# A change to a kernel

A Trainium2 kernel in raw Bass. Each change is traced through the code before it is run; then its result is given, and at the end why.

## The inputs

From the reference program:

~~~python
D_MODEL = 1024
BATCH = 1
SEQ = 256
DEPTH = 1
HEAD_DIM = 64
BRANCH_WIDTH = D_MODEL // 2
N_BRANCHES = 4
N_HEADS = BRANCH_WIDTH // HEAD_DIM
SSM_HEADS = N_HEADS
SSM_GROUPS = 2
SSM_STATE = 128
SSM_CONV = 4
SSM_CHUNK = 256
SSM_BC = SSM_GROUPS * SSM_STATE
SSM_CONV_DIM = BRANCH_WIDTH + 2 * SSM_BC
MOBA_BLOCK = 256
MOBA_TOPK = 3
MOBA_Q_CHUNK = 64
FOX_Q_BLOCK = 128
SWA_WINDOW = 128
SWA_KV_HEADS = 2
REL_BUCKETS = 32
REL_MAX_EXACT = REL_BUCKETS // 2
REL_MAX_DISTANCE = 1024
N_BIAS_HEADS = 2 * N_HEADS
D_FF = 256 * math.ceil(8 * D_MODEL / 3 / 256)
NORM_EPS = 1e-6
SPLIT_SIZES = (
    BRANCH_WIDTH,
    SSM_CONV_DIM,
    SSM_HEADS,
    3 * BRANCH_WIDTH,
    3 * BRANCH_WIDTH,
    N_HEADS,
    BRANCH_WIDTH,
    2 * SWA_KV_HEADS * HEAD_DIM,
    N_BRANCHES * D_MODEL,
)
D_IN_PROJ = sum(SPLIT_SIZES)
SPLIT_POINTS = [int(v) for v in np.cumsum(SPLIT_SIZES)[:-1]]
CHUNK = 64
Q_BLOCK = 128
N_MIX_HEADS = D_MODEL // HEAD_DIM
RWKV_DECAY_LORA = 64
def setup_inputs(seed=0):
    out = dict(first_inputs(seed))
    for name, value in second_inputs(seed + 1).items():
        if name != "x":
            out[name + "_2"] = value
    return out
def setup_inputs(seed=0):
    import zlib
    import numpy as np
    out = dict(_drawn_inputs(seed))
    spreads = {}
    factors = {'conv_b': 3.3,
     'sinks': 2.795,
     'rwkv_w2_2': 6.622,
     'rwkv_a0_2': 4.159,
     'rwkv_k_k_2': 118.866,
     'rwkv_k_a_2': 3.15,
     'rwkv_gn_g_2': 15.496,
     'rwkv_gn_b_2': 39.949,
     'mla_q_norm_g_2': 8.0,
     'mla_kv_norm_g_2': 8.0,
     'mla_q_qk_g_2': 8.0,
     'mla_k_qk_g_2': 8.0,
     'gdn_o_norm_g_2': 13.124,
     'ln_ffn_g_2': 3.564,
     'rwkv_r_k_2': 4.069}
    for name, (base, spread) in spreads.items():
        noise = np.random.default_rng([zlib.crc32(name.encode()), seed]).standard_normal(out[name].shape)
        drawn = base * np.exp(spread * noise) if base else spread * noise
        out[name] = jnp.asarray(drawn.astype(out[name].dtype))
    for name, factor in factors.items():
        out[name] = (out[name] * factor).astype(out[name].dtype)
    return out
~~~

## The kernel

This version passes the check below. Parts that the changes do not touch are left out, as marked.

~~~python
from contextlib import ExitStack
import concourse.bass as bass
from concourse import mybir
F32 = mybir.dt.float32
F32R = mybir.dt.float32r
I32 = mybir.dt.int32
ALU = mybir.AluOpType
ACT = mybir.ActivationFunctionType
AX_X = mybir.AxisListType.X
P = 128
S = 256
TT = S // P
D = 1024
KD = D // P
# ... lines 15 to 41 left out
JOBS = [("in1", i, j) for i in range(11) for j in range(2)]
# ... lines 43 to 49 left out
JOB_AT = {j: k for k, j in enumerate(JOBS)}
SPLIT_IN2 = 3
SPLIT = ("in1", "branch", "out1", "ffn1", "down1", "out2", "ffn2", "down2")
# ... lines 53 to 55 left out
_first = PIECES.index(("out2", 0, 0))
PIECES[_first:_first + 4] = [("out2", i, j) for j in range(2) for i in range(2)]
PIECE_AT = {p: k for k, p in enumerate(PIECES)}
# ... lines 59 to 67 left out
CONSTS = [("ident", 128), ("causal", 256), ("ssd_mask", 384), ("mla_mask", 256), ("ones", 256)]
# ... lines 69 to 79 left out
UNITS = [(b, h) for b in (2, 0, 1, 3) for h in range(NH)]
# ... lines 81 to 86 left out
TOKEN_CHUNKS = [("in1", 5), ("in1", 9), ("in1", 10), ("out1", 0), ("out1", 1), ("out2", 0), ("out2", 1)]
# ... lines 88 to 91 left out
def ring(names, banks, start=0):
    return [(name, banks[(start + k) % len(banks)]) for k, name in enumerate(names)]
HIGH = [4, 5, 6, 7]
ALL8 = [4, 5, 6, 7, 0, 1, 2, 3]
FILLS = norm_fills(0) + [(("table",), 4)]
FILLS += [(("dt_T",), 5), (("xs_T", 0), 6), (("xs_T", 1), 7), (("cb", 0), 4), (("cb", 1), 5)]
FILLS += [(("y_T", i, b), 4 + 2 * (i % 2) + b) for i in range(4) for b in range(2)]
FILLS += [(("mix_T", b), 4 + b) for b in range(4)]
FILLS += norm_fills(1) + [(("down1", b), 4 + b) for b in range(4)]
# ... lines 101 to 110 stand in the diff
PLACES = sorted((matrix(c, h), c, h) for c in range(2) for h in range(RH))
BETWEEN = {("rw", 1): [("av", 0), ("av", 1)], ("rw", 2): [("gq_r", 0), ("gq_r", 1)], ("rw", 3): [("gk_r", 0), ("gk_r", 1)],
           ("rw", 4): [("decay", g) for g in range(3)], ("rw", 5): [("beta", 0), ("beta", 1)],
           ("rw", 6): [("g_e",), ("g_k",)] + [("gkk", g) for both in HALVES for g in both],
           ("gd", 1): [("st",), ("gqk", 0), ("gqk", 1)], ("gd", 2): [("sa", 1), ("gqk", 2), ("gqk", 3)],
           ("gd", 3): [("gn_mean", 0), ("gn_mean", 1), ("gqk", 4), ("gqk", 5)]}
AFTER = {("gd", 1): [("r1", 0), ("r1", 1)], ("gd", 2): [("y", 0), ("y", 1)],
         ("gd", 3): [("gv_T", 0), ("gv_T", 1), ("gk_T",), ("gn_ss",)], ("gd", 4): [("gn_r", 0), ("gn_r", 1)]}
def inverse_fills(fam):
    out = []
    for lv in range(1, LEVELS):
        out += [(fam, "p", lv, g) for g in range(3)] + BETWEEN.get((fam, lv), [])
        out += [(fam, "t" if lv < LEVELS - 1 else "tt", lv, g) for g in range(3)] + AFTER.get((fam, lv), [])
# ... lines 124 to 130 stand in the diff
FILL_USES = []
_seen = [0] * 8
for _name, _b in FILLS:
    FILL_USES.append(_seen[_b])
    _seen[_b] += 1
def build(nc, x, weights, params, params2, consts, tables, rel_bias, norm_final, positions, table_dram, out):
    with ExitStack() as ctx:
# ... lines 138 to 140 left out
        def sem(name):
            if name not in sems:
                sems[name] = ctx.enter_context(nc.semaphore(name))
            return sems[name]
# ... lines 145 to 153 left out
        HN = placed("HN", [P, TT, D])
        HT = placed("HT", [P, KD, S])
        PRM = sb("PRM", [P, NP1])
        CST = sb("CST", [P, NC])
        NF = sb("NF", [P, D])
# ... lines 159 to 161 left out
        STAT = sb("STAT", [P, 64])
# ... lines 163 to 169 left out
        OVER_HT, OVER_HN = over("OVER_HT", "HT", 0, [KD, S]), over("OVER_HN", "HN", 0, [KD, S])
        FIRST_HIGH, FIRST_LOW = over("FIRST_HIGH", "BIAS", 0, [KD, S]), over("FIRST_LOW", "BIAS", KD * S, [KD, S])
        IN2_HIGH, IN2_LOW = over("IN2_HIGH", "ARENA", 11008, [KD, S]), over("IN2_LOW", "ARENA", 13056, [KD, S])
# ... lines 173 to 184 left out
        def area(at, *shape):
            n = 1
            for v in shape:
                n *= v
            a = ARENA[:, at:at + n]
            if len(shape) == 2:
                a = a.rearrange("p (a b) -> p a b", a=shape[0])
            return a
# ... lines 193 to 209 left out
        ident = cst("ident")
# ... lines 211 to 231 left out
        STG = area(22784, 2, 512)
# ... lines 233 to 235 left out
        A3, KK, GM, BON, GG, LW, G3, E3, T3 = [area(2816 + 768 * i, 3, S) for i in range(9)]
        GZ = area(9728, 12, S)
        GQ, GK, GV, GGT = [GZ[:, 3 * i:3 * i + 3, :] for i in range(4)]
# ... lines 239 to 255 left out
        GROWS = HN[0:HD, 0, 768:1024]
# ... lines 257 to 268 left out
        YM = NF[:, 0:512].rearrange("p (t w) -> p t w", t=TT)
        YT2 = HT
# ... lines 271 to 274 left out
        def job_bank(job):
            return BK[JOB_AT[job] % 4]
# ... lines 277 to 279 left out
        def fill_out(ins, name):
            ins.then_inc(sem(f"fill_out{FILLS[FILL_AT[name]][1]}"), 1)
        def wait_fill_out(eng, name):
            f = FILL_AT[name]
            eng.wait_ge(sem(f"fill_out{FILLS[f][1]}"), FILL_USES[f] + 1)
        def job_arrived(eng, job):
            eng.wait_ge(sem("jobs_written"), JOB_AT[job] + 1)
            return job_bank(job)
        def job_out(ins, job):
            ins.then_inc(sem(f"job_out{JOB_AT[job] % 4}"), 1)
        def wait_job_out(eng, job):
            j = JOB_AT[job]
            eng.wait_ge(sem(f"job_out{j % 4}"), j // 4 + 1)
# ... lines 293 to 313 left out
        def wait_piece_used(eng, k):
# ... lines 315 to 317 left out
            elif kind in ("ffn1", "ffn2", "in1", "in2"):
                eng.wait_ge(sem("jobs_written"), JOB_AT[kind, i, j] + 1)
            elif kind == "branch":
                eng.wait_ge(sem("jobs_written"), JOB_AT[kind, i, 2 * j + 1] + 1)
            elif kind in ("out1", "out2"):
                eng.wait_ge(sem("jobs_written"), JOB_AT[kind, i, 1] + 1)
# ... lines 324 to 333 left out
        def wait_gate_piece_used(eng, p):
            i, j = GATE_PIECES[p]
            if j == 3:
                eng.wait_ge(sem("jobs_written"), JOB_AT["gate", i, 1] + 1)
# ... lines 338 to 342 left out
        NU = len(UNITS)
        block = ctx.enter_context(nc.Block())
        @block.sync
        def _(sp):
            for k, (kind, i, width) in enumerate(CHUNKS):
                if k >= NRING:
# ... lines 349 to 351 left out
                    else:
                        sp.wait_ge(sem("jobs_written"), max(JOB_AT[j] for j in JOBS if j[:2] == (was, n)) + 1)
# ... lines 354 to 366 left out
        SPARE = STAT[:, 62:63]
# ... lines 368 to 375 left out
        SMALL = [STAT[:, 52 + i:53 + i] for i in range(2)]
# ... lines 377 to 382 left out
        def _(pe):
# ... lines 384 to 390 left out
            def open_fill(name):
                f = state["fill"]
                assert FILLS[f][0] == name, (FILLS[f], name)
                b = FILLS[f][1]
                if FILL_USES[f]:
                    pe.wait_ge(sem(f"fill_out{b}"), FILL_USES[f])
                return BK[b]
# ... lines 398 to 403 left out
            def close_fill(ins):
                state["fill"] += 1
                ins.then_inc(sem("fills_written"), 1)
            def open_job(job):
                j = state["job"]
                assert JOBS[j] == job, (JOBS[j], job)
                if j >= 4:
                    pe.wait_ge(sem(f"job_out{j % 4}"), j // 4)
                return BK[j % 4]
            def close_job(ins):
                state["job"] += 1
                ins.then_inc(sem("jobs_written"), 1)
            def chunk(kind, i, k, n):
                slot, turn = weight_slots(kind, i)
                pe.wait_ge(sem(f"weights_in{slot}"), 16 * turn)
                return rings[slot][:, 0:k * n].rearrange("p (k n) -> p k n", k=k)
            def product_f(o, w, a, n=P):
                for k in range(KD):
                    wait_operand(k)
                    ins = pe.matmul(o, w[:, k, a:a + n], HT[:, k, :], start=(k == 0), stop=(k == KD - 1))
                return ins
# ... lines 425 to 462 left out
            def f_job(kind, i, j):
                w = chunk(kind, i, KD, 4 * P)
                o = open_job((kind, i, j))
                for t in range(2):
                    ins = product_f(o[:, t * S:(t + 1) * S], w, (2 * j + t) * P)
                close_job(ins)
# ... lines 469 to 620 left out
            def branch_T(i):
                if i == 0:
                    pe.wait_ge(sem("ya_ready"), 2)
                    pe.wait_ge(sem("heads_done"), NU)
# ... lines 625 to 647 left out
            def down(kind, high, low, nk, ready, fills):
                o = [bank_of((fills, b)) for b in range(4)]
                for b in range(4):
                    f = FILL_AT[fills, b]
                    pe.wait_ge(sem(f"fill_out{FILLS[f][1]}"), FILL_USES[f])
# ... lines 653 to 755 left out
            for k in range(KD):
                for t, pb in enumerate((0, 32)):
                    ins = pe.matmul(o[pb:pb + RH, 0:S], w[:, k, 384 + RH * t:384 + RH * (t + 1)], HT[:, k, :],
                                    start=(k == 0), stop=(k == KD - 1))
            close_job(ins)
            pe.wait_ge(sem("mla_qk_ready"), 1)
            for n, src in enumerate((QM, KM)):
                for b in range(2):
                    o = open_fill(("mla_T", 2 * n + b))
                    for j in range(2):
                        for tt in range(TT):
                            ins = pe.transpose(o[0:QK, j * S + tt * P:j * S + (tt + 1) * P],
                                               src[:, tt * MH + 2 * b + j, :], ident)
                    close_fill(ins)
            for b in range(4):
                wait_fill_out(pe, ("mla_T", b))
            w = chunk("in2", 4, KD, 512)
            for u in range(NU, NU + MH + 1):
                if u < NU + MH:
                    scores(u)
                if u > NU:
                    probs_T(u - 1)
                if u < NU + MH:
                    j, t = divmod(u - NU, 2)
                    o = open_job(("in2", 4, j)) if t == 0 else job_bank(("in2", 4, j))
                    ins = product_f(o[:, t * S:(t + 1) * S], w, (u - NU) * P)
                    if t:
                        close_job(ins)
                if u > NU:
                    values(u - 1)
            pe.wait_ge(sem("heads_done"), NU + MH)
# ... lines 787 to 800 left out
            pe.wait_ge(sem("selectors_by_act"), 1)
            close_fill(row_sums(open_fill(("kk_ss",))[:, 0:P], T3))
            f_job("in2", 5, 0)
# ... lines 804 to 812 stand in the diff
            close_fill(row_sums(o[:, P:2 * P], GSQ[1]))
            pe.wait_ge(sem("rw_factors"), 1)
            pe.wait_ge(sem("factors_by_pool"), 1)
            for name, src in ((("b_T",), A3), (("k_T",), K3)):
                o = open_fill(name)
                for t in range(3):
                    ins = pe.transpose(o[:, t * P:(t + 1) * P], src[:, t, 0:P], ident)
                close_fill(ins)
            for c in range(2):
                o = open_fill(("v_T", c))
# ... lines 823 to 836 stand in the diff
                for gs in HALVES:
                    banks = open_halves((kind, gs[0]), (kind, gs[1]))
                    yield [(o, n, *PLACES[2 * g + n]) for n in range(2) for o, g in zip(banks, gs)]
            for spots in head_pairs("by_b"):
                for o, n, m, c, h in spots:
                    pb, t = place(h)
                    pe.matmul(o[:, n * S:n * S + P], A3[pb:pb + HD, t, c * P:(c + 1) * P],
                              R3[pb:pb + HD, t, c * P:(c + 1) * P], start=True, stop=True)
                for q in range(2):
                    for o, n, m, c, h in spots:
                        pb, t = place(h)
                        a = c * P + q * HD
                        ins = pe.matmul(o[q * HD:(q + 1) * HD, n * S + P:(n + 1) * S], A3[pb:pb + HD, t, a:a + HD],
# ... lines 850 to 855 stand in the diff
                    pb, t = place(h)
                    ins = pe.matmul(o[:, n * S:(n + 1) * S].rearrange("p (q w) -> p q w", q=2),
                                    K3[pb:pb + HD, t, c * P:(c + 1) * P],
                                    both[pb:pb + HD, :, t * S + c * P:t * S + (c + 1) * P], start=True, stop=True)
                    if n == 1:
                        close_fill(ins)
            def removed_values():
                for g in range(6):
                    wait_fill_out(pe, ("by_k", g))
                for c in range(2):
                    wait_fill_out(pe, ("v_T", c))
                for c in range(2):
                    o = open_fill(("av", c))
# ... lines 869 to 876 left out
            def solve(name, fam, rhs, c):
                o = open_fill(name)
# ... lines 879 to 925 left out
            def rwkv_between(lv):
                if lv == 1:
                    removed_values()
                elif lv == 2:
                    pe.wait_ge(sem("norm_rows"), 2)
# ... lines 931 to 959 left out
            def delta_between(lv):
                if lv == 1:
                    wait_fill_out(pe, ("sa", 0))
# ... lines 963 to 981 left out
            def delta_after(lv):
# ... lines 983 to 985 left out
                elif lv == 2:
                    wait_fill_out(pe, ("sa", 1))
# ... lines 988 to 1002 left out
                elif lv == 4:
                    pe.wait_ge(sem("norm_rows"), 3)
# ... lines 1005 to 1046 left out
            def wait_inverse(fam):
                for g in range(3):
                    wait_fill_out(pe, (fam, "tt", LEVELS - 1, g))
                pe.wait_ge(sem("halves_zeroed"), 3 if fam == "rw" else 6)
            inverse("rw", rwkv_between)
            wait_inverse("rw")
# ... lines 1053 to 1056 left out
            wait_inverse("gd")
# ... lines 1058 to 1060 left out
            for b in range(4):
                pe.wait_ge(sem(f"fill_out{b}"), sum(bank == b for _, bank in FILLS))
            def out2(dc, tt, ks):
# ... lines 1064 to 1077 left out
            out2(0, 0, (0, 1))
            wait_fill_out(pe, ("du", 0))
            o = open_fill(("gst",))
# ... lines 1081 to 1086 left out
            out2(0, 0, (2, 3))
            wait_fill_out(pe, ("gst",))
            carried("gr1", lambda t: GKE[:, t, :])
            out2(0, 1, (0, 1))
            wait_fill_out(pe, ("gr1", 0))
            wait_fill_out(pe, ("gr1", 1))
            solve(("du", 1), "gd", GVT, 1)
            out2(0, 1, (2, 3))
# ... lines 1095 to 1098 left out
            out2(1, 0, range(4))
            pe.wait_ge(sem("o_squares"), 2)
            close_fill(row_sums(open_fill(("o_ss",))[:, 0:P], GQ))
            out2(1, 1, range(4))
            pe.wait_ge(sem("norm_rows"), 4)
            spread_rows([("o_r", 0), ("o_r", 1)], KROWS)
            for k in range(4, KD):
                for tt in range(TT):
                    out2(0, tt, (k,))
            for tt in range(TT):
                out2(1, tt, range(4, KD))
# ... lines 1110 to 1121 left out
            m = n - 8
            return ("in2", 4 + m // 4, (m % 4) // 2), m % 2, GZ[:, m, :]
        STAGED = {job: n for n, job in enumerate(
# ... lines 1125 to 1130 stand in the diff
                act.dma_start(X[:, tt, :], x[0, tt * P:(tt + 1) * P, :]).then_inc(sem(f"x{tt}_in"), 16)
            act.dma_start(CST[:, 0:P], consts[:, 0:P]).then_inc(sem("params_in"), 16)
            act.dma_start(PRM[:, :], params).then_inc(sem("params_in"), 16)
# ... lines 1134 to 1141 left out
            def warm_root():
                act.activation(SPARE, SMALL[0], ACT.Sqrt)
            def half_squares(m, tt, dc):
# ... lines 1145 to 1150 left out
                else:
                    wait_job_out(act, ("out1" if m == 1 else "out2", dc, tt))
# ... lines 1153 to 1162 left out
            def token_root(m, tt):
# ... lines 1164 to 1168 left out
                else:
                    act.activation(RMS[:, tt:tt + 1], SUMSQ[:, tt:tt + 1], ACT.Sqrt, bias=SMALL[0], scale=1.0 / D)\
                        .then_inc(sem("token_roots"), 1)
            def scale_second(m):
                act.wait_ge(sem("token_scales"), 2 * TOKEN_NORMS[m] + 2)
                src, scale = (HN, TWO_SCALES[:, 1, 1:2]) if m == 2 else (X, RSTD[:, 1:2])
                act.activation(HN[:, 1, 512:D], src[:, 1, 512:D], ACT.Copy, scale=scale).then_inc(sem("hn1_second"), 1)
            def split_high(k):
# ... lines 1177 to 1187 left out
                elif k >= 2 and kind != "out2":
                    wait_piece_used(act, k - 2)
                act.activation(piece_parts(k)[0], piece_source(k), ACT.Copy).then_inc(sem("pieces_high"), 1)
            def norm_gains(n):
                gain = [prm("norm_mix", 0, 8), prm("norm_ffn", 0, 8), prm("ln_mix", 0, 8), prm("ln_ffn", 0, 8)][n]
                high = (FIRST_HIGH, OVER_HT, IN2_HIGH, OVER_HT)[n]
                for b in range(4):
                    o = fill_arrived(act, ("norm", n, b))
                    for j in range(2):
                        k = 2 * b + j
                        ins = act.activation(high[:, k, :], o[:, j * S:(j + 1) * S], ACT.Copy, scale=gain[:, k:k + 1])
                    ins.then_inc(sem("operand_high"), 1)
            def stage(job, reader):
                o = job_arrived(act, job)
                n = len(stage_readers)
# ... lines 1203 to 1209 stand in the diff
                if p >= len(GATE_PIECES):
                    return
                slot, turn = weight_slots("gate", GATE_PIECES[p][0])
# ... lines 1213 to 1216 left out
                act.activation(high, src, ACT.Copy).then_inc(sem("gate_high"), 1)
            def conv_tap(n, release=True):
                job, half, _ = conv_tile(n)
                w, bias = conv_weights(n)
                if n < 8 and half == 0:
                    split_high(2 * job[1] + job[2] + 2)
                o = stage(job, ("conv_sum", min(n + 2, 17))) if half == 0 else job_bank(job)
                if n >= 2:
                    act.wait_ge(sem("conv_done"), n - 1)
                src = o[:, half * S:(half + 1) * S]
                if n < 8:
                    ins = act.activation(ACC[:, n % 2, :], src, ACT.Identity, bias=bias, scale=w[3])
                else:
                    ins = act.activation(ACC[:, n % 2, :], src, ACT.Copy, scale=w[3])
                ins.then_inc(sem("conv_tap"), 1)
                if half and release:
                    act.wait_ge(sem("conv_tap"), n + 1)
                    act.sem_inc(sem(f"job_out{JOB_AT[job] % 4}"), 1)
            def conv_tanh(n):
                act.wait_ge(sem("conv_sum"), n + 1)
                act.activation(TH[:, n % 2, :], ACC[:, n % 2, :], ACT.Tanh).then_inc(sem("conv_tanh"), 1)
            def convs(first, last):
                for n in range(first, last):
                    conv_tap(n)
                    if n > first:
                        conv_tanh(n - 1)
                conv_tanh(last - 1)
            def take(job, dst, scale=1.0):
                o = job_arrived(act, job)
                job_out(act.activation(dst, o[:, :], ACT.Copy, scale=scale), job)
            def take_fill(name, dst, n, scale=1.0, rows=P):
                o = fill_arrived(act, name)
                fill_out(act.activation(dst, o[0:rows, 0:n], ACT.Copy, scale=scale), name)
            def flat(t):
                return t.rearrange("p a b -> p (a b)")
# ... lines 1252 to 1285 left out
            for tt in range(TT):
                o = job_arrived(act, ("in1", 10, tt))
                act.activation(SILZ[:, tt, :], o[:, :], ACT.Tanh, scale=0.5).then_inc(sem("z_tanh"), 1)
# ... lines 1289 to 1307 left out
            def take_probs_T(u):
# ... lines 1309 to 1313 left out
                act.activation(PT_[:, u % 2, :], BK[6][:, 0:384], ACT.Copy).then_inc(sem("probsT_by_act"), 1)
# ... lines 1315 to 1339 left out
            act.wait_ge(sem("heads_done"), NU)
# ... lines 1341 to 1374 left out
            for c in range(FF1_CHUNKS):
# ... lines 1376 to 1380 left out
                act.activation(SG[:, c % 2, :], o[:, :], ACT.Tanh, scale=0.5).then_inc(sem("ffn_tanh"), 1)
# ... lines 1382 to 1405 left out
            def shift_tiles(i, j, tiles):
# ... lines 1407 to 1414 left out
                act.activation(STG[:, k % 2, 0:n], o[:, 0:n], ACT.Copy)
                for n, rt in enumerate(tiles):
                    ins = act.activation(RZ[:, rt, :], o[:, n * S:(n + 1) * S], ACT.Copy, scale=one_minus_mu[:, rt:rt + 1])
                job_out(ins, ("in2", i, j))
# ... lines 1419 to 1422 left out
            act.activation(LATE_ROWS[0:32, :], rows[HD:HD + 32, :], ACT.Copy)
            act.activation(LATE_ROWS[32:HD, :], rows[0:32, :], ACT.Copy)
            act.activation(levels[HD:P, 0:5, 0:HD], levels[HD:P, 0:5, HD:P], ACT.Copy).then_inc(sem("selectors_by_act"), 1)
# ... lines 1426 to 1432 left out
            act.activation(LO[0:HD, 0, :], LO[0:HD, 0, :], ACT.Tanh)
            act.activation(LO[:, 1, :], LO[:, 1, :], ACT.Tanh, scale=0.5).then_inc(sem("lora_by_act"), 1)
# ... lines 1435 to 1437 left out
            for n, (dst, bias, tiles) in enumerate(((LW, "w0", (0, 1)), (A3, "a0", (0, 1)), (LW, "w0", (2,)), (A3, "a0", (2,)))):
                o = fill_arrived(act, ("lora", n))
                for j, t in enumerate(tiles):
                    ins = act.activation(dst[:, t, :], o[:, j * S:(j + 1) * S], ACT.Tanh, scale=0.5, bias=prm2(bias, t))
                fill_out(ins, ("lora", n))
            take_fill(("rw_g", 0), flat(GG[:, 0:2, :]), 512, 0.5)
            take_fill(("rw_g", 1), GG[:, 2, :], S, 0.5)
            for tt in range(TT):
                take_fill(("mla_q", tt), flat(QM[:, tt * MH:(tt + 1) * MH, :]), MH * QK)
            act.wait_ge(sem("decay_sums"), 1)
            act.activation(EGC, G3[:, :, P + HD - 1], ACT.Exp)
            act.activation(E3[:, :, :], E3[:, :, :], ACT.Exp).then_inc(sem("decay_exp"), 1)
# ... lines 1450 to 1453 left out
            act.activation(BETA, BETA, ACT.Tanh, scale=0.5).then_inc(sem("beta_tanh"), 1)
            for n, dst in enumerate((QTm, KTm)):
                for b in range(2):
                    take_fill(("mla_T", 2 * n + b), flat(dst[0:QK, 2 * b:2 * b + 2, :]), 512, rows=QK)
            for u in range(NU, NU + MH + 1):
                if u < NU + MH:
                    exps(u)
                if u > NU:
                    take_probs_T(u - 1)
                if u == NU:
                    act.wait_ge(sem("sp_minus_abs"), 2)
                    act.activation(GSPT, GSPT, ACT.Exp).then_inc(sem("sp_exp"), 1)
                elif u == NU + 1:
                    act.wait_ge(sem("sp_exp1"), 2)
                    act.activation(GSPT, GSPT, ACT.Ln).then_inc(sem("sp_ln"), 1)
                elif u == NU + 2:
                    act.wait_ge(sem("gdn_cumulated"), 1)
# ... lines 1471 to 1506 stand in the diff
                    for g in range(3):
                        take_fill((fam, "p", lv, g), flat(PMC[:, 4 * g:4 * g + 4, :]), 256)
# ... lines 1509 to 1511 left out
                for g in range(3):
                    o = fill_arrived(act, (fam, "p", LEVELS - 1, g))
                    fill_out(act.activation(flat(PMC[HD:P, 4 * g:4 * g + 4, :]), o[HD:P, 0:256], ACT.Copy),
# ... lines 1515 to 1517 left out
                act.activation(VD[fam][HD:P, :, :], UM[fam][HD:P, :, :], ACT.Copy).then_inc(sem("halves_by_act"), 1)
                for g in range(3):
                    o = fill_arrived(act, (fam, "tt", LEVELS - 1, g))
                    fill_out(act.activation(flat(VD[fam][0:HD, 4 * g:4 * g + 4, :]), o[0:HD, 0:256], ACT.Copy, scale=-1.0),
                             (fam, "tt", LEVELS - 1, g))
            def rwkv_between(lv):
                if lv == 1:
                    for c in range(2):
                        take_fill(("av", c), RR[:, c, :], 384, -1.0)
                elif lv == 5:
# ... lines 1528 to 1532 left out
                    for q in range(2):
                        half = slice(q * HD, (q + 1) * HD)
                        ins = act.activation(CORNERS[half], GAT[half, :, half], ACT.Copy)
                    ins.then_inc(sem("corners_by_act"), 1)
                elif lv == 6:
                    for n in range(6):
                        o = fill_arrived(act, ("gkk", n))
                        ins = act.activation(flat(STRICT["gd"][:, 2 * n:2 * n + 2, :]), o[:, 0:2 * P], ACT.Copy)
                        fill_out(ins, ("gkk", n))
            def delta_between(lv):
                if lv == 2:
                    take_fill(("sa", 1), SA[:, 1, :], 384)
                elif lv == 4:
                    act.activation(OVER_HN[:, 3:5, :], YT2[:, 3:5, :], ACT.Copy).then_inc(sem("y2_high"), 1)
            def delta_after(lv):
                if lv == 2:
                    take_fill(("y", 0), flat(YE[:, 0:2, :]), 512)
                    take_fill(("y", 1), YE[:, 2, :], S)
                elif lv == 3:
                    act.wait_ge(sem("decayed_by_pool"), 4)
                    for c in range(2):
                        take_fill(("gv_T", c), GVT[:, c, :], 384)
                    take_fill(("gk_T",), GKT, 384)
                    row_roots(("gn_ss",), NROWS, P, 1.0 / HD, 1)
                elif lv == 5:
                    act.wait_ge(sem("y2_ready"), 1)
                    act.activation(OVER_HN[:, 0:3, :], YT2[:, 0:3, :], ACT.Copy).then_inc(sem("y2_high"), 1)
                    split_high(out2)
            out2 = PIECE_AT["out2", 0, 0]
# ... lines 1562 to 1572 left out
            for t in range(3):
                act.wait_ge(sem("y2_ready"), 2 + t)
                act.activation(OVER_HN[:, 5 + t, :], YT2[:, 5 + t, :], ACT.Copy).then_inc(sem("y2_high"), 1)
# ... lines 1576 to 1602 left out
        def _(dve):
# ... lines 1604 to 1610 left out
            def flat(t):
                return t.rearrange("p a b -> p (a b)")
            def token_scale(m, tt):
# ... lines 1614 to 1626 left out
                if m == 2:
                    ins = dve.reciprocal(TWO_SCALES[:, tt, :], TWO_SCALES[:, tt, :])
                    src, scale = HN, TWO_SCALES[:, tt, 1:2]
                else:
                    ins = dve.reciprocal(RSTD[:, tt:tt + 1], RMS[:, tt:tt + 1])
# ... lines 1632 to 1659 left out
            def take(job, dst, scale=1.0):
                o = job_arrived(dve, job)
                job_out(dve.tensor_scalar(dst, o[:, :], scale, None, ALU.mult), job)
# ... lines 1663 to 1669 left out
            def conv_taps(n):
                job, half, _ = conv_tile(n)
                w, _ = conv_weights(n)
# ... lines 1673 to 1679 stand in the diff
                    ins = dve.scalar_tensor_tensor(out=a, in0=o[:, 0:S - d], scalar=w[tap], in1=a,
                                                   op0=ALU.mult, op1=ALU.add)
                    if tap:
                        link(ins)
                ins.then_inc(sem("conv_sum"), 1)
            def conv_out(n):
                dve.wait_ge(sem("conv_tanh"), n + 1)
                dve.scalar_tensor_tensor(out=conv_tile(n)[2], in0=TH[:, n % 2, :], scalar=1.0, in1=ACC[:, n % 2, :],
                                         op0=ALU.add, op1=ALU.mult).then_inc(sem("conv_done"), 1)
            def convs(first, last):
                for n in range(first, last):
                    conv_taps(n)
                    if n > first:
                        conv_out(n - 1)
                conv_out(last - 1)
# ... lines 1695 to 1698 left out
            link(dve.tensor_scalar(negident[:, :], ident, -1.0, None, ALU.mult))
            dve.tensor_tensor(PICK[0][:, :], ident[:, 0:NH], ident[:, 32:32 + NH], ALU.add)
# ... lines 1701 to 1711 left out
            o = job_arrived(dve, ("in1", 0, 0))
            dve.tensor_copy(DK1, o[:, 0:S])
            job_out(dve.tensor_copy(DV1[:, :, :], o[:, S:2 * S].rearrange("p (t w) -> p t w", t=TT)), ("in1", 0, 0))
            split_low(3)
            o = job_arrived(dve, ("in1", 0, 1))
            dve.tensor_scalar(SPX[:, 0:S], o[0:NH, 0:S], prm("dt_bias")[0:NH, :], None, ALU.add)
            job_out(dve.tensor_scalar(SPX[:, S:2 * S], o[32:32 + NH, 0:S], prm("forget_bias")[32:32 + NH, :], -1.0,
# ... lines 1719 to 1833 left out
            for i in range(4):
                for j in range(4):
                    dc, tt = divmod(j, 2)
                    job = ("branch", i, j)
# ... lines 1838 to 1880 left out
            for c in range(FF1_CHUNKS):
# ... lines 1882 to 1892 left out
                dve.sem_inc(sem(f"job_out{JOB_AT['ffn1', c, 1] % 4}"), 1)
# ... lines 1894 to 1979 left out
            dve.tensor_tensor(E3[:, :, :], GM[:, :, :], LW[:, :, :], ALU.subtract).then_inc(sem("decay_sums"), 1)
# ... lines 1981 to 1990 left out
            wait_fill_out(dve, ("mla_kv", 0))
            wait_fill_out(dve, ("mla_kv", 1))
            wait_fill_out(dve, ("mla_q", 0))
            wait_fill_out(dve, ("mla_q", 1))
# ... lines 1995 to 2022 left out
            o = job_arrived(dve, ("in2", 3, 2))
            link(dve.tensor_copy(GAX, o[32:32 + RH, 0:S]))
            dve.tensor_scalar(GAX, GAX, prm2("g_dtb")[0:RH, :], None, ALU.add)
            job_out(dve.tensor_copy(BETA, o[0:RH, 0:S]), ("in2", 3, 2))
            wait_job_out(dve, ("in2", 3, 2))
            dve.sem_inc(sem("beta_in"), 1)
            def delta_rule_rows(u):
                if u == NU:
# ... lines 2031 to 2034 left out
                elif u == NU + 1:
                    dve.wait_ge(sem("sp_exp"), 2)
                    dve.tensor_scalar(GSPT, GSPT, 1.0, None, ALU.add).then_inc(sem("sp_exp1"), 1)
                elif u == NU + 2:
# ... lines 2039 to 2046 left out
                elif u == NU + 3:
# ... lines 2048 to 2050 left out
                    dve.tensor_tensor(DECAY_PARTS[32:32 + RH, 0:S], GCUM, high.bitcast(F32), ALU.subtract)\
                        .then_inc(sem("gdn_parts"), 1)
            dve.wait_ge(sem("residual_by_pool"), TT)
# ... lines 2054 to 2062 stand in the diff
                ins = dve.tensor_scalar(T3[:, t, :], A3[:, t, :], -1.0, prm2("k_a", t), ALU.add, ALU.mult)
            link(ins)
            link(dve.scalar_tensor_tensor(out=flat(K3), in0=flat(T3), scalar=1.0, in1=flat(K3), op0=ALU.add,
# ... lines 2066 to 2070 left out
            for name, a, b in ((("kk_r", 0), 0, 2), (("kk_r", 1), 2, 3)):
                o = fill_arrived(dve, name)
                fill_out(dve.tensor_tensor(flat(KK[:, a:b, :]), flat(KK[:, a:b, :]), o[:, 0:(b - a) * S], ALU.mult), name)
                wait_fill_out(dve, name)
# ... lines 2075 to 2100 stand in the diff
            dve.transpose(at[:, :, HD:P], at[:, :, 0:HD]).then_inc(sem("masks_turned"), 1)
            fill_arrived(dve, ("v_T", 1))
            for q in range(2):
                half = slice(q * HD, (q + 1) * HD)
                ins = dve.tensor_copy(EYES[half], negident[half, half])
            link(ins)
            def start_inverse(fam, g):
                um, tm = UM[fam][:, 4 * g:4 * g + 4, :], TMC[:, 4 * g:4 * g + 4, :]
                at = STRICT[fam][:, 4 * g:4 * g + 4, 0:HD]
                link(dve.tensor_tensor(um, at, level_mask(0) if fam == "rw" else um, ALU.mult))
# ... lines 2111 to 2125 left out
            def inverse(fam, part, after=None):
# ... lines 2127 to 2135 left out
                dve.wait_ge(sem("halves_by_act"), 1 if fam == "rw" else 2)
# ... lines 2137 to 2195 left out
            def delta_between(lv):
                if lv == 1:
                    dve.wait_ge(sem("decay_exp"), 3)
# ... lines 2199 to 2203 left out
                    inner_products(HALVES[0])
                elif lv == 2:
                    inner_products(HALVES[1])
                elif lv == 3:
# ... lines 2208 to 2214 left out
                    inner_products(HALVES[2])
                elif lv == 4:
                    wait_fill_out(dve, ("gn_ss",))
                    dve.reciprocal(NROWS, NROWS).then_inc(sem("norm_rows"), 1)
# ... lines 2219 to 2222 left out
                    dve.tensor_tensor(OVER_HT[:, 3:5, :], YT2[:, 3:5, :], OVER_HN[:, 3:5, :].bitcast(F32), ALU.subtract)\
                        .then_inc(sem("y2_split"), 1)
            def delta_after(lv):
# ... lines 2226 to 2228 left out
                elif lv == 4:
# ... lines 2230 to 2235 left out
                    dve.tensor_tensor(YT2[:, 0:3, :], YE[:, :, :], BON[:, :, :], ALU.add).then_inc(sem("y2_ready"), 1)
                elif lv == 5:
                    dve.wait_ge(sem("y2_high"), 2)
                    dve.tensor_tensor(OVER_HT[:, 0:3, :], YT2[:, 0:3, :], OVER_HN[:, 0:3, :].bitcast(F32), ALU.subtract)\
                        .then_inc(sem("y2_split"), 1)
# ... lines 2241 to 2246 stand in the diff
                    ins = dve.tensor_tensor(dst[:, 2 * g:2 * g + 2, :], o[:, :, q, :],
                                            bc(prm2(mask, 0, P).unsqueeze(1), [P, 2, P]), ALU.mult)
                fill_out(ins, ("by_k", g))
            inverse("rw", rwkv_between)
            inverse("gd", delta_between, delta_after)
            split_low(PIECE_AT["out2", 0, 0])
# ... lines 2253 to 2256 left out
            split_low(PIECE_AT["out2", 1, 0])
            for name, tiles in ((("o", 0), (0, 1)), (("o", 1), (2,))):
                o = fill_arrived(dve, name)
                dve.wait_ge(sem("o_squares"), name[1] + 1)
                for n, t in enumerate(tiles):
                    ins = dve.scalar_tensor_tensor(out=GKB[:, t, :], in0=o[:, n * S:(n + 1) * S], scalar=prm2("o_norm"),
                                                   in1=GGT[:, t, :], op0=ALU.mult, op1=ALU.mult)
                fill_out(ins, name)
            split_low(PIECE_AT["out2", 0, 1])
            wait_fill_out(dve, ("o_ss",))
            wait_fill_out(dve, ("o", 1))
            dve.reciprocal(KROWS, KROWS).then_inc(sem("norm_rows"), 1)
            def last_low(t):
                dve.wait_ge(sem("y2_high"), 3 + t)
                dve.tensor_tensor(OVER_HT[:, 5 + t, :], YT2[:, 5 + t, :], OVER_HN[:, 5 + t, :].bitcast(F32), ALU.subtract)\
                    .then_inc(sem("y2_split"), 1)
            for name, tiles in ((("o_r", 0), (0, 1)), (("o_r", 1), (2,))):
                o = fill_arrived(dve, name)
                for n, t in enumerate(tiles):
                    ins = dve.tensor_tensor(YT2[:, 5 + t, :], GKB[:, t, :], o[:, n * S:(n + 1) * S], ALU.mult)
# ... lines 2277 to 2280 left out
                dve.sem_inc(sem(f"fill_out{FILLS[FILL_AT[name]][1]}"), 1)
            last_low(2)
            wait_piece_used(dve, PIECE_AT["out2", 1, 0])
            split_low(PIECE_AT["out2", 1, 1])
            add_out("out2", 1.0, ((), (4,)))
# ... lines 2286 to 2302 left out
        def _(pool):
# ... lines 2304 to 2363 left out
            pool.wait_ge(sem("decay_exp"), 3)
# ... lines 2365 to 2379 left out
            for g in range(6):
                wait_fill_out(pool, ("by_b", g))
# ... lines 2382 to 2405 left out
def kernel(**inputs):
# ... lines 2407 to 2424 left out
    r, k, v, zw_za, zg, lat, gd = np.split(w2, np.cumsum([384, 384, 384, 128, 128, 416]), axis=1)
    rw = np.concatenate([zw_za, zg, k, v, r], axis=1)
# ... lines 2427 to 2436 left out
        "out2": lambda i: k_tiles(a["w_out_2"][0][:, i * 512:(i + 1) * 512]),
# ... lines 2438 to 2486 left out
    after = np.where(key >= t, 0.0, NEG)
# ... lines 2488 to 2507 left out
~~~

## The check

Each version is built for the chip and then run in the instruction-level simulator with its race detector on. The run must end, and the outputs must be finite and agree with the reference within bounds. A version can fail by a data race, a semaphore race, a deadlock, NaN or inf, wrong values, a read of memory that it has not written, or a refusal by the build. The simulator fills memory that was never written with NaN and refuses most reads of bytes that still belong to an earlier tile.

## Change 1, to the kernel above

~~~diff
--- before.py
+++ after.py
@@ -101,10 +101,9 @@
 FILLS += norm_fills(2)
 FILLS += ring([("mla_ss",), ("lora", 0), ("lora", 1), ("lora", 2), ("lora", 3), ("rw_g", 0), ("rw_g", 1),
                ("mla_q", 0), ("mla_q", 1), ("mla_kv", 0), ("mla_kv", 1)] + [("mla_T", b) for b in range(4)]
-              + [("kk_ss",), ("kk_r", 0), ("kk_r", 1), ("bonus", 0), ("bonus", 1), ("g_ss",)]
-              + [("b_T",), ("k_T",), ("v_T", 0), ("v_T", 1), ("yM_T",)], HIGH)
+              , HIGH)
 HALVES = [(0, 1), (2, 3), (4, 5)]
-MATS = [(kind, g) for kind in ("by_b", "by_k") for both in HALVES for g in both]
+BY_B, BY_K = [[(kind, g) for both in HALVES for g in both] for kind in ("by_b", "by_k")]
 def matrix(c, h):
     n = c * 3 + h // 2
     return 4 * (n // 2) + 2 * (h % 2) + n % 2
@@ -124,7 +123,10 @@
     return out
 POST = [("du", 0), ("gst",), ("gr1", 0), ("gr1", 1), ("du", 1), ("o", 0), ("o", 1), ("o_ss",),
         ("o_r", 0), ("o_r", 1)]
-FILLS += ring(MATS + inverse_fills("rw") + [("sa", 0)] + inverse_fills("gd"), ALL8)
+FILLS += [(("kk_ss",), 7), (("kk_r", 0), 4), (("kk_r", 1), 5), (("bonus", 0), 6), (("bonus", 1), 7), (("g_ss",), 4),
+          (("b_T",), 5), (("k_T",), 6), (("v_T", 0), 7), (("v_T", 1), 5)]
+FILLS += ring(BY_B, [6, 7, 5]) + [(("yM_T",), 6)]
+FILLS += ring(BY_K + inverse_fills("rw") + [("sa", 0)] + inverse_fills("gd"), [0, 1, 2, 3, 7, 4, 5, 6])
 FILLS += ring(POST, HIGH)
 FILLS += norm_fills(3) + [(("down2", b), 4 + b) for b in range(4)]
 FILL_AT = {name: k for k, (name, _) in enumerate(FILLS)}
@@ -804,9 +806,10 @@
             pe.wait_ge(sem("norm_rows"), 1)
             spread_rows([("kk_r", 0), ("kk_r", 1)], KROWS)
             f_job("in2", 5, 1)
-            f_job("in2", 6, 0)
-            f_job("in2", 6, 1)
             head_sums([("bonus", 0), ("bonus", 1)], T3, "rw_squares", 2)
+            w = chunk("in2", 6, KD, 512)
+            last_conv = open_job(("in2", 6, 0))
+            product_f(last_conv[:, 0:S], w, 0)
             pe.wait_ge(sem("gdn_squares"), 2)
             o = open_fill(("g_ss",))
             row_sums(o[:, 0:P], GSQ[0])
@@ -823,14 +826,7 @@
                 for t in range(3):
                     ins = pe.transpose(o[:, t * P:(t + 1) * P], V3[:, t, c * P:(c + 1) * P], ident)
                 close_fill(ins)
-            o = open_fill(("yM_T",))
-            for j in range(2):
-                for tt in range(TT):
-                    ins = pe.transpose(o[:, j * S + tt * P:j * S + (tt + 1) * P],
-                                       YM[:, tt, j * P:(j + 1) * P], ident)
-            close_fill(ins)
-            for j in range(JOB_AT["out2", 0, 0] - 4, JOB_AT["out2", 0, 0]):
-                wait_job_out(pe, JOBS[j])
+            close_job(product_f(last_conv[:, S:2 * S], w, P))
             def place(h):
                 return HD * (h % 2), h // 2
             def head_pairs(kind):
@@ -850,6 +846,15 @@
                                         ARENA[pb:pb + HD, 3584 + t * S + a:3584 + t * S + a + P], start=True, stop=True)
                         if q == 1 and n == 1:
                             close_fill(ins)
+            f_job("in2", 6, 1)
+            o = open_fill(("yM_T",))
+            for j in range(2):
+                for tt in range(TT):
+                    ins = pe.transpose(o[:, j * S + tt * P:j * S + (tt + 1) * P],
+                                       YM[:, tt, j * P:(j + 1) * P], ident)
+            close_fill(ins)
+            for j in range(JOB_AT["out2", 0, 0] - 4, JOB_AT["out2", 0, 0]):
+                wait_job_out(pe, JOBS[j])
             both = ARENA[:, 2048:2048 + 2 * 1536].rearrange("p (q w) -> p q w", q=2)
             for spots in head_pairs("by_k"):
                 for o, n, m, c, h in spots:
@@ -1125,6 +1130,8 @@
             [("in1", i, j) for i in (1, 2) for j in range(2)]
             + [("in2", 1, 0), ("in2", 1, 1), ("in2", 2, 0), ("in2", 2, 1), ("in2", 3, 0), ("in2", 3, 1)]
             + [("in2", 4, 0), ("in2", 4, 1), ("in2", 5, 0), ("in2", 5, 1), ("in2", 6, 0)])}
+        def staged(job):
+            return (area(15872, 2, 512) if job[0:2] == ("in2", 4) else STG)[:, STAGED[job] % 2, :]
         @block.scalar
         def _(act):
             for tt in range(TT):
@@ -1203,7 +1210,7 @@
                 if n >= 2:
                     act.wait_ge(sem(stage_readers[n - 2][0]), stage_readers[n - 2][1])
                 stage_readers.append(reader)
-                act.activation(STG[:, n % 2, :], o[:, :], ACT.Copy)
+                act.activation(staged(job), o[:, :], ACT.Copy)
                 return o
             stage_readers = []
             def gate_high(p):
@@ -1471,36 +1478,50 @@
                     act.activation(EGCUM, GCUM, ACT.Exp)
                     act.activation(EKEND, GCUM[:, 0:P], ACT.Exp, bias=GCUM[:, P - 1:P], scale=-1.0)\
                         .then_inc(sem("gdn_rows"), 1)
+                if u >= NU + 2:
+                    conv_tap(u - NU + 6)
+                if u >= NU + 3:
+                    conv_tanh(u - NU + 5)
+            conv_tap(11)
+            conv_tanh(10)
+            conv_tanh(11)
             def row_roots(name, rows, n, scale, eps):
                 o = fill_arrived(act, name)
                 fill_out(act.activation(rows, o[0:HD, 0:n], ACT.Sqrt, bias=SMALL[eps][0:HD, :], scale=scale), name)
             act.wait_ge(sem("heads_by_pool"), 1)
             row_roots(("kk_ss",), KROWS, P, 1.0, 0)
+            conv_tap(12)
+            conv_tap(13)
             act.wait_ge(sem("alpha_ready"), 1)
             act.activation(E3[:, :, :], GM[:, :, :], ACT.Exp, scale=-1.0).then_inc(sem("decay_exp"), 1)
             act.wait_ge(sem("decay_exp"), 2)
             act.activation(GM[:, :, :], GM[:, :, :], ACT.Exp).then_inc(sem("decay_exp"), 1)
-            convs(8, 12)
-            convs(12, 16)
+            conv_tanh(12)
+            conv_tanh(13)
+            conv_tap(14)
+            conv_tap(15)
             act.wait_ge(sem("conv_done"), 14)
             for src, dst in zip((GQ, GK), GSQ):
                 act.activation(dst[:, :, :], src[:, :, :], ACT.Square).then_inc(sem("gdn_squares"), 1)
-            conv_tap(16)
-            conv_tanh(16)
-            o = job_arrived(act, ("in2", 6, 0))
-            act.activation(GGT[:, 0, :], o[:, S:2 * S], ACT.Tanh, scale=0.5).then_inc(sem("gg_tanh"), 1)
-            o = job_arrived(act, ("in2", 6, 1))
-            act.activation(flat(GGT[:, 1:3, :]), o[:, :], ACT.Tanh, scale=0.5).then_inc(sem("gg_tanh"), 1)
-            row_roots(("g_ss",), GROWS, 2 * P, 1.0, 0)
+            conv_tanh(14)
+            conv_tanh(15)
             take_fill(("b_T",), BTk, 384)
             take_fill(("k_T",), KTk, 384)
             for c in range(2):
                 take_fill(("v_T", c), VT[:, c, :], 384)
-            take_fill(("yM_T",), flat(YT2[:, 3:5, :]), 512)
+            conv_tap(16)
+            act.activation(GGT[:, 0, :], job_bank(("in2", 6, 0))[:, S:2 * S], ACT.Tanh, scale=0.5)\
+                .then_inc(sem("gg_tanh"), 1)
+            conv_tanh(16)
             for g in range(6):
                 o = fill_arrived(act, ("by_b", g))[:, :].rearrange("p (n q w) -> p n q w", n=2, q=2)
                 act.activation(STRICT["rw"][:, 2 * g:2 * g + 2, :], o[:, :, 1, :], ACT.Copy).then_inc(sem("strict_by_act"), 1)
                 fill_out(act.activation(MB[:, 2 * g:2 * g + 2, :], o[:, :, 0, :], ACT.Copy), ("by_b", g))
+            row_roots(("g_ss",), GROWS, 2 * P, 1.0, 0)
+            act.activation(SPARE, SMALL[0], ACT.Tanh)
+            o = job_arrived(act, ("in2", 6, 1))
+            act.activation(flat(GGT[:, 1:3, :]), o[:, :], ACT.Tanh, scale=0.5).then_inc(sem("gg_tanh"), 1)
+            take_fill(("yM_T",), flat(YT2[:, 3:5, :]), 512)
             def inverse(fam, part, after=None):
                 turn = 0 if fam == "rw" else 1
                 for lv in range(1, LEVELS - 1):
@@ -1673,7 +1694,7 @@
                 if n < 8 and half == 0:
                     split_low(2 * job[1] + job[2] + 2)
                 dve.wait_ge(sem("conv_tap"), n + 1)
-                o = STG[:, STAGED[job] % 2, half * S:(half + 1) * S]
+                o = staged(job)[:, half * S:(half + 1) * S]
                 for tap in (2, 1, 0):
                     d = 3 - tap
                     a = ACC[:, n % 2, d:S]
@@ -2054,9 +2075,16 @@
             for u in range(NU, NU + MH + 1):
                 if u < NU + MH:
                     bias_scores(u)
+                if u >= NU + 2:
+                    conv_taps(u - NU + 6)
+                if u >= NU + 3:
+                    conv_out(u - NU + 5)
                 if u > NU:
                     finish_head(u - 1)
                 delta_rule_rows(u)
+            conv_taps(11)
+            conv_out(10)
+            conv_out(11)
             wait_fill_out(dve, ("kk_ss",))
             dve.reciprocal(KROWS, KROWS).then_inc(sem("norm_rows"), 1)
             for t in range(3):
@@ -2075,26 +2103,26 @@
             dve.tensor_tensor(A3[:, :, :], KK[:, :, :], A3[:, :, :], ALU.mult)
             dve.wait_ge(sem("decay_exp"), 1)
             dve.tensor_tensor(KK[:, :, :], KK[:, :, :], E3[:, :, :], ALU.mult).then_inc(sem("alpha_ready"), 1)
-            convs(8, 12)
-            convs(12, 16)
+            conv_taps(12)
+            conv_taps(13)
+            conv_out(12)
+            conv_out(13)
+            dve.wait_ge(sem("decay_exp"), 3)
+            dve.tensor_tensor(A3[:, :, :], A3[:, :, :], E3[:, :, :], ALU.mult).then_inc(sem("rw_factors"), 1)
+            conv_taps(14)
             for name, a, b in ((("bonus", 0), 0, 2), (("bonus", 1), 2, 3)):
                 o = fill_arrived(dve, name)
                 fill_out(dve.tensor_tensor(flat(BON[:, a:b, :]), o[:, 0:(b - a) * S], flat(V3[:, a:b, :]), ALU.mult),
                          name)
-            dve.wait_ge(sem("decay_exp"), 3)
-            dve.tensor_tensor(A3[:, :, :], A3[:, :, :], E3[:, :, :], ALU.mult).then_inc(sem("rw_factors"), 1)
+            conv_taps(15)
+            conv_out(14)
+            conv_out(15)
             conv_taps(16)
-            conv_out(16)
             dve.wait_ge(sem("gg_tanh"), 1)
             job_out(dve.scalar_tensor_tensor(out=GGT[:, 0, :], in0=GGT[:, 0, :], scalar=1.0,
                                              in1=job_bank(("in2", 6, 0))[:, S:2 * S], op0=ALU.add, op1=ALU.mult),
                     ("in2", 6, 0))
-            dve.wait_ge(sem("gg_tanh"), 2)
-            job_out(dve.scalar_tensor_tensor(out=flat(GGT[:, 1:3, :]), in0=flat(GGT[:, 1:3, :]), scalar=1.0,
-                                             in1=job_bank(("in2", 6, 1))[:, :], op0=ALU.add, op1=ALU.mult),
-                    ("in2", 6, 1))
-            wait_fill_out(dve, ("g_ss",))
-            dve.reciprocal(GROWS, GROWS).then_inc(sem("norm_rows"), 1)
+            conv_out(16)
             eyes = bc(EYES.unsqueeze(1), [P, 4, HD])
             dve.wait_ge(sem("selectors_by_act"), 1)
             at = prm2("levels", P, 4 * P).rearrange("p (l w) -> p l w", l=4)
@@ -2241,6 +2269,12 @@
             for g in range(3):
                 dve.wait_ge(sem("strict_by_act"), 2 * g + 2)
                 start_inverse("rw", g)
+            wait_fill_out(dve, ("g_ss",))
+            dve.reciprocal(GROWS, GROWS).then_inc(sem("norm_rows"), 1)
+            dve.wait_ge(sem("gg_tanh"), 2)
+            job_out(dve.scalar_tensor_tensor(out=flat(GGT[:, 1:3, :]), in0=flat(GGT[:, 1:3, :]), scalar=1.0,
+                                             in1=job_bank(("in2", 6, 1))[:, :], op0=ALU.add, op1=ALU.mult),
+                    ("in2", 6, 1))
             for g in range(6):
                 o = fill_arrived(dve, ("by_k", g))[:, :].rearrange("p (n q w) -> p n q w", n=2, q=2)
                 for q, dst, mask in ((1, SK, "strict"), (0, MK, "incl")):
~~~

### Trace

1. The diff, hunk by hunk.
 - FILLS: `kk_ss` to `v_T` get explicit banks, BY_B rings over 6,7,5, `yM_T` takes 6, and BY_K plus the inverse fills ring over 0,1,2,3,7,4,5,6.
 - PE: bonus moves ahead of `("in2", 6, 0)`, whose second half closes after `v_T`. `("in2", 6, 1)`, `yM_T` and the four job waits move behind by_b.
 - `staged(job)`: jobs `("in2", 4, *)` go to ARENA 15872..16896, the others to STG. The ACT writer and DVE reader both use it.
 - ACT: convs 8 to 10 enter the MLA head loop, 11 follows it, and 12 to 16 are interleaved. The tanh of `("in2", 6, 1)`, the `g_ss` root and the `yM_T` take move after by_b.
 - DVE: conv_taps and conv_out enter the head loop. The rest is interleaved, and the GROWS reciprocal and second GGT product move after start_inverse.

2. Fill order and banks. PE opens kk_ss, kk_r, bonus, g_ss, b_T, k_T, v_T, by_b, yM_T, by_k, which is the order of FILLS, so the assert in `open_fill` holds. Banks: kk_ss 7, kk_r 4 and 5, bonus 6 and 7, g_ss 4, b_T 5, k_T 6, v_T 7 and 5, by_b 6,7,5,6,7,5, yM_T 6, by_k 0,1,2,3,7,4. g_ss stays in bank 4 until ACT takes it after by_b, and its next user is `("by_k", 5)`. by_b never needs bank 4, so the delay closes.

3. Do by_k fills in banks 0 to 3 meet live jobs? The loop `for j in range(JOB_AT["out2", 0, 0] - 4, ...)` with `wait_job_out(pe, JOBS[j])` still stands before `head_pairs("by_k")`. Its last job, `("in2", 6, 1)`, is released by DVE after start_inverse, which needs `strict_by_act` up to 6 from ACT's by_b loop. That loop needs only PE's by_b fills, issued earlier. ACT then does g_ss, the tanh and yM_T. No cycle here in the printed lines.

4. `("in2", 6, 0)`. PE computes the first half, then g_ss, b_T, k_T and v_T, and closes it with the second half. ACT reaches `conv_tap(16)` after taking v_T, so it does not block PE. `gg_tanh` 1 comes from GGT[:, 0], which DVE awaits after `conv_taps(16)`. ACT issues tap 16 first and then that tanh. This closes.

5. Staging indices. STAGED gives `("in2", 4, 0)` 10, `(4, 1)` 11, `(5, 0)` 12, `(5, 1)` 13, `(6, 0)` 14. Stage 12 waits for reader 10, ("conv_sum", 10), which conv_taps(9) supplies. Writer and reader use the same `staged`. Whether 15872..16896, or GZ from 9728, is free during the head loop depends on left-out layout lines, so it stays undecided.

6. The head loop, with MH = 4 (`QTm` is filled two heads at a time for two b). The last trip is u = NU+4. PE closes `("in2", 4, 0)` at u = NU+1 and `(4, 1)` at NU+3, so job arrival suits conv_tap(8) at NU+2 and conv_tap(10) at NU+4.

7. ACT at u = NU+2, in queue order: `exps`, `take_probs_T(NU+1)`, then the branch `elif u == NU + 2: act.wait_ge(sem("gdn_cumulated"), 1)`, the EGCUM and EKEND activations, and only then `conv_tap(8)`, which raises `conv_tap` from 8 to 9.

8. DVE at u = NU+2, in queue order: `bias_scores(NU+2)`, then `conv_taps(8)`, whose line is `dve.wait_ge(sem("conv_tap"), n + 1)`, so 9. After it come `finish_head(NU+1)` and `delta_rule_rows(NU+2)`. The Trainium skill ("PSUM — Partial Sum Buffer") gives the VectorE and ScalarE queues as strict FIFO, so nothing overtakes a blocked wait.

9. Who raises `gdn_cumulated`? The chain is: DVE at NU gives sp_minus_abs, ACT exponentiates, DVE at NU+1 does `GSPT + 1.0` with `sp_exp1`, and ACT at NU+1 does Ln with `sp_ln`. The branch NU+1 of delta_rule_rows is printed whole and contains no cumulation. The branch `elif u == NU + 2` is left out (lines 2039 to 2046). The branch NU+3 already subtracts from GCUM. Cumulation needs the logarithm, so it fits the NU+2 branch on DVE, matching the trip-for-trip handshake of the two preceding trips. The increment line itself is not printed; a Pool producer cannot be excluded outright.

10. Does an order exist with that producer? ACT needs gdn_cumulated 1 before conv_tap reaches 9. DVE needs conv_tap 9 before it can reach delta_rule_rows(NU+2), which gives gdn_cumulated 1. Earlier conv taps 0 to 7 leave the count at 8, so no surplus meets 9. In the previous code, convs 8 onward stood after both loops, so this cycle was absent. Even with a Pool cumulation, any rows that DVE prepares for it in the NU+2 branch would close the same ring.

11. Trip NU+3, had NU+2 passed: ACT conv_tap(9) then conv_tanh(8); DVE conv_taps(9) then conv_out(8), which wants conv_tanh 9. At NU+4 conv_tap(10) wants conv_done 9, from conv_out(8). These counts are sound, so only the placement relative to the delta rows is at fault.

12. The later interleave. DVE conv_out(12) and (13) wait on conv_tanh 13 and 14, which ACT issues after alpha_ready and the two exponentials; alpha_ready precedes conv_taps(12) on DVE. conv_tap(14) wants conv_done 13, from conv_out(12). `rw_factors` needs decay_exp 3, raised before conv_tanh(12). Closed.

13. Weighing. Fill banks, job releases and later conv counts hold. The arena overlaps are unseen. The mutual wait of steps 7 to 10 is met on every schedule if, as the printed handshakes indicate, DVE's NU+2 rows feed gdn_cumulated. The forecast is a stop in the MLA head loop at u = NU+2, with ACT on gdn_cumulated and DVE on conv_tap.

Verdict before the run: it deadlocks (chance of passing: 14 in 100).

### Result

The version deadlocked.

~~~text
DeadlockException: Deadlock detected!
simulate(): machine quiescent with 13 timeline(s) still parked — deadlock:
  Core 0: ACT waits for DVE, DVE waits for ACT.
  Core 0: ACT is stuck at I-8345 (Activation, kernel.py:1478): gdn_cumulated (Sem209) is 0 and must be >= 1. DVE I-9910 (TensorScalarPtr, kernel.py:2065) would add 1, but comes 9 instructions after I-9894, where DVE is stuck.
  Core 0: DVE is stuck at I-9894 (TensorScalarPtr, kernel.py:1701): conv_tap (Sem179) is 8 and must be >= 9. ACT I-8351 (Activation, kernel.py:1237) would add 1, but comes 4 instructions after I-8345, where ACT is stuck; 8 more instructions would add to it.
  Core 0: SP is stuck at I-201 (DMACopy, kernel.py:359): jobs_writ
~~~

## Trying a fix

Step 10 found this fault. ACT waits at line 1478 for `gdn_cumulated` 1, with its `conv_tap` 9 four instructions later. DVE waits at line 1701 for that 9, with line 2065's increment nine instructions later, settling step 9's producer as DVE.

~~~diff
--- before.py
+++ after.py
@@ -2076,11 +2076,11 @@
                 if u < NU + MH:
                     bias_scores(u)
+                if u > NU:
+                    finish_head(u - 1)
+                delta_rule_rows(u)
                 if u >= NU + 2:
                     conv_taps(u - NU + 6)
                 if u >= NU + 3:
                     conv_out(u - NU + 5)
-                if u > NU:
-                    finish_head(u - 1)
-                delta_rule_rows(u)
             conv_taps(11)
             conv_out(10)
~~~

DVE now raises `gdn_cumulated` before `conv_taps(8)` waits, so ACT passes to `conv_tap(8)`. The next trip's `bias_scores` waits behind convolution work whose ACT partner belongs to the trip already reached, and the counts through convolution 11 close. The main risk is a fault the stop hid: the staging at 15872 or the earlier GZ writes may overlap live head data in the left-out layout. Chance of passing: 66 in 100.

The patched version passed the check.

The pass confirms that the order on DVE was the whole fault the check could meet, and that the feared overlap at 15872 or in GZ did not show. It was not run on a chip. The patch cures the cycle and weakens no wait. The convolutions stay in the head loop, but on each trip DVE's taps now follow `finish_head` and the delta rows. ACT's tap block could instead have moved ahead of its branches.

## Why change 1 failed

The deciding rule is that neither queue passes a blocked wait: the Trainium skill ("PSUM — Partial Sum Buffer") gives the ScalarE and VectorE queues as strict FIFO. Before the change both head loops ended before convolution 8, so the gdn handshake never stood between a tap and its reader. A chip would hang too, since both waits are real instructions in in-order streams; not run.

The trace in hindsight. The forecast was right, and by the true cause. Steps 7 and 8 decided it and hold. Step 9 rested on left-out lines when it placed the producer in DVE's NU+2 branch, and said so; the result settles that DVE raises `gdn_cumulated`, so the Pool doubt in steps 9 and 10 falls away. Step 5 left open whether ARENA 15872 to 16896 is free; the failing run does not settle it, but the patched version keeps `staged(job)` unchanged and passed the check. Step 6 inferred MH = 4. The later counts of steps 11 and 12 could be met only once the cycle was gone, and the patched version ran through them.

To carry over. When work with its own two-engine handshake is merged into a loop that already carries another, write out both engines' order within one trip and check that no two waits form a cycle, in which each engine's wait needs an increment that the other engine issues only after its own wait.
